# A change to a kernel

A Trainium2 kernel in raw Bass. Each change is traced through the code before it is run; then its result is given, and at the end why.

## The inputs

From the reference program:

~~~python
D_MODEL = 1024
BATCH = 1
SEQ = 512
DEPTH = 1
EPS = 1e-6
CONV_CH = 512
CONV_K = 31
N_HEADS = 8
HEAD_DIM = 64
ATT_W = N_HEADS * HEAD_DIM
N_IDX_HEADS = 4
IDX_DIM = 64
TOPK_MAX = 256
Q_BLOCK = 128
NUM_BUCKETS = 32
MAX_DISTANCE = 128
SSM_HEADS = 8
SSM_HEAD_DIM = 64
SSM_INNER = SSM_HEADS * SSM_HEAD_DIM
SSM_GROUPS = 2
SSM_STATE = 128
SSM_CONV_K = 4
SSM_XBC = SSM_INNER + 2 * SSM_GROUPS * SSM_STATE
CHUNK = 128
D_MIX = CONV_CH + ATT_W + SSM_INNER
COL_SIZES = [CONV_CH, CONV_CH,
             ATT_W, ATT_W, ATT_W,
             N_IDX_HEADS * IDX_DIM, IDX_DIM, N_IDX_HEADS,
             SSM_INNER, SSM_XBC, SSM_HEADS]
SPLITS = [int(v) for v in np.cumsum(COL_SIZES)[:-1]]
D_IN = int(sum(COL_SIZES))
D_FF = 2816
FFN_CONV_K = 3
kernel_name = "hybrid_conv_dsa_ssd_block"
_drawn_inputs = setup_inputs
def setup_inputs(seed: int = 0) -> dict:
    key = jax.random.key(seed)
    ks = jax.random.split(key, 24)
    f32 = jnp.float32
    nrm = lambda k, shape, scale: jax.random.normal(k, shape, f32) * scale
    gain = lambda k, shape: 1.0 + 0.05 * jax.random.normal(k, shape, f32)
    dt0 = jnp.exp(jax.random.uniform(ks[14], (DEPTH, SSM_HEADS), f32, math.log(1e-3), math.log(1e-1)))
    return {
        "x": jax.random.normal(ks[0], (BATCH, SEQ, D_MODEL), f32),
        "rel_bias": nrm(ks[1], (NUM_BUCKETS, N_HEADS), 0.1),
        "norm_mix_g": gain(ks[2], (DEPTH, D_MODEL)),
        "w_in": nrm(ks[3], (DEPTH, D_MODEL, D_IN), D_MODEL ** -0.5),
        "conv_dw_w": nrm(ks[4], (DEPTH, CONV_K, CONV_CH), CONV_K ** -0.5),
        "conv_dw_b": nrm(ks[5], (DEPTH, CONV_CH), 0.02),
        "conv_ln_g": gain(ks[6], (DEPTH, CONV_CH)),
        "conv_ln_b": nrm(ks[7], (DEPTH, CONV_CH), 0.02),
        "q_norm_g": gain(ks[8], (DEPTH, HEAD_DIM)),
        "k_norm_g": gain(ks[9], (DEPTH, HEAD_DIM)),
        "ssm_conv_w": nrm(ks[10], (DEPTH, SSM_CONV_K, SSM_XBC), SSM_CONV_K ** -0.5),
        "ssm_conv_b": nrm(ks[11], (DEPTH, SSM_XBC), 0.02),
        "dt_bias": dt0 + jnp.log(-jnp.expm1(-dt0)),
        "a_log": jnp.log(jax.random.uniform(ks[12], (DEPTH, SSM_HEADS), f32, 1.0, 16.0)),
        "d_skip": gain(ks[13], (DEPTH, SSM_HEADS)),
        "ssm_norm_g": gain(ks[15], (DEPTH, SSM_INNER)),
        "w_out": nrm(ks[16], (DEPTH, D_MIX, D_MODEL), D_MIX ** -0.5),
        "norm_ffn_g": gain(ks[17], (DEPTH, D_MODEL)),
        "w_up": nrm(ks[18], (DEPTH, D_MODEL, 2 * D_FF), D_MODEL ** -0.5),
        "ffn_conv_w": nrm(ks[19], (DEPTH, FFN_CONV_K, 2 * D_FF), FFN_CONV_K ** -0.5),
        "ffn_conv_b": nrm(ks[20], (DEPTH, 2 * D_FF), 0.02),
        "w_down": nrm(ks[21], (DEPTH, D_FF, D_MODEL), D_FF ** -0.5),
    }
def setup_inputs(seed=0):
    import zlib
    import numpy as np
    out = dict(_drawn_inputs(seed))
    spreads = {}
    factors = {'rel_bias': 7.377,
     'conv_dw_b': 4.379,
     'conv_ln_g': 2.891,
     'conv_ln_b': 8.0,
     'q_norm_g': 8.0,
     'k_norm_g': 8.0,
     'ssm_conv_b': 3.871,
     'd_skip': 4.747,
     'ffn_conv_b': 4.471}
    for name, (base, spread) in spreads.items():
        noise = np.random.default_rng([zlib.crc32(name.encode()), seed]).standard_normal(out[name].shape)
        drawn = base * np.exp(spread * noise) if base else spread * noise
        out[name] = __import__('jax').numpy.asarray(drawn.astype(out[name].dtype))
    for name, factor in factors.items():
        out[name] = (out[name] * factor).astype(out[name].dtype)
    return out
~~~

## The kernel

This version passes the check below. Parts that the changes do not touch are left out, as marked.

~~~python
from contextlib import ExitStack
import numpy as np
import concourse.bass as bass
from concourse import mybir
ALU = mybir.AluOpType
ACT = mybir.ActivationFunctionType
AX_X = mybir.AxisListType.X
F32 = mybir.dt.float32
F32R = mybir.dt.float32r
BF16 = mybir.dt.bfloat16
P = 128
SEQ, DM = 512, 1024
NT = SEQ // P
KD = DM // P
EPS = 1e-6
CONV_CH, CONV_K = 512, 31
NH, HD = 8, 64
NPAIR = NH // 2
NIH, ID = 4, 64
TOPK = 128
NBUCKET, MAXDIST = 32, 128
SH, SP_, SG, SK = 8, 64, 2, 4
D_FF, FK = 2816, 3
NF = D_FF // P
COLS = np.cumsum([0, CONV_CH, CONV_CH, 512, 512, 512, NIH * ID, ID, NIH, 512, 1024, SH])
C_CA, C_CG, C_Q, C_K, C_V, C_IQ, C_IK, C_IW, C_Z, C_XBC, C_DT = [int(v) for v in COLS[:-1]]
MASKED = -3.0e38
TAKEN = -3.3e38
NG = 640
R_CB, R_LG, R_LB, R_SW, R_SB, R_FB = 0, 4, 8, 12, 44, 52
R_QG, R_KG = 96, 97
R_SG = 98
N_ROW0 = 102
R_CW = N_ROW0
R_FW = R_CW + CONV_K * 4
N_PRM = R_FW + FK * 2 * NF
MIX_TILE = {"att": 4, "conv": 0, "ssm": 8}
CHUNKS = [("conv", 0), ("iq", 0), ("conv", 1)]
# ... lines 39 to 46 left out
ND = 2 * NP2
NRAW, NHI, NPART, AHEAD = 4, 3, 5, 4
NSLOT = 2
PE_MASK = LOGIT = SEGACT = True
UNIT_AT = [0, 1, 2, 3, 4, 6, 7, 9, 11, 13, 15, 17, 19, 21, 23, 25]
BF_CONSTS = 3
def bucket_onehot():
    n = np.maximum(np.arange(NG) - (P - 1), 0)
    nf = np.maximum(n, 1).astype(np.float32)
    half = NBUCKET // 2
    large = half + (np.log(nf / np.float32(half)) / np.float32(np.log(MAXDIST / half))
                    * np.float32(NBUCKET - half)).astype(np.int32)
    b = np.where(n < half, n, np.minimum(large, NBUCKET - 1))
    return (np.arange(NBUCKET)[:, None] == b[None, :]).astype(np.float32)
FILL = {6: "aa", 7: "aaa", 8: "aaa", 10: "1121", 11: "1212", 12: "31213", 14: "2131",
# ... lines 62 to 67 left out
POOL_SLOTS = {1: {15: 1, 16: 2, 21: 2, 22: 1, 23: 2, 24: 2, 29: 2, 30: 2, 31: 1, 32: 2, 33: 2,
                  34: 1, 35: 2, 36: 1, 37: 2, 38: 2, 39: 1, 40: 2, 41: 1},
              2: {43: 1, 44: 2, 45: 1, 46: 2, 47: 2, 48: 1, 49: 2, 50: 1, 51: 2, 52: 2, 53: 1,
                  54: 2, 55: 1, 56: 2, 57: 2, 58: 1, 59: 2, 60: 2, 61: 1, 62: 1}}
LN_SLOTS = (66, 66, 67, 67)
LNT_SLOTS = (69, 69, 70, 70)
CLO_SLOTS = (70, 70, 71, 71)
LATE_LO = CHUNKS.index(("out", ("att", 1)))
SSD_SLOTS = (68, 72, 76, 80)
DW_POOL = (1, 2)
POOL_COLS = 640
POOL_LO = []
def turn_banks(b):
    return 1 if 2 * P * (b + 1) <= 512 else 2
def make_plan():
    slots = [[("mg", n // 4, n % 4)] for n in range(4 * UP0)]
    front = [[] for _ in slots]
    def put(n, *steps):
        slots[n] += steps
    fill = [[] for _ in slots]
# ... lines 88 to 94 left out
    def spread(steps, a, b):
        for i, st_ in enumerate(steps):
            fill[a + i * (b - a + 1) // len(steps)].append(st_)
    at = {c: 4 * n for n, c in enumerate(CHUNKS[:UP0])}
# ... lines 99 to 176 left out
        (g, half), t = CHUNKS[c // 4][1], c % 4
        put(c + 1, ("wo", g, half, t))
    last = 4 * UP0 - 1
# ... lines 180 to 189 left out
PLAN = [("sqx", 0), ("norm", 0), ("sqx", 1), ("sqx", 2), ("norm", 1), ("sqx", 3), ("norm", 2),
        ("norm", 3), ("hTev", 0), ("hTev", 1), ("hi", 0), ("hTev", 2), ("hTev", 3), ("hTlo", 0),
        ("hTlo", 1), ("hTlo", 2), ("hTlo", 3), ("lo", 0), ("wsplit",)] + make_plan()
HT_LAST = ("hT", NT - 1, 1)
# ... lines 194 to 196 left out
    def group(*key):
        nonlocal n
        acc.append(key)
        n += 1
        step[key] = n
# ... lines 202 to 275 left out
HIGH = []
# ... lines 277 to 284 left out
FFN_BANK = [(len(ACC) + i) % 4 for i in range(4)]
ROUND0 = [(len(ACC) + i) // 4 for i in range(4)]
RING = {}
for ring, groups, first, count in (("acc", ACC, 0, 4), ("aux", AUX, 4, 3), ("out", OUT, 7, 1)):
    for n, g in enumerate(groups):
        RING[g] = (ring, n, first + n % count, n // count)
PAIR_BANK = [(7, 4), (5, 6), tuple(FFN_BANK[0:2]), tuple(FFN_BANK[2:4])]
FIRST = (("m6", 1, 0), ("m2", 0, 2), ("m4", 2, 3), ("m1", 3, 1))
SECOND = (("m5", 2, 0), ("m3", 0, 2), ("m7", 1, 1))
DRAINS = [(len(ACC) + 3 - b) // 4 for b in range(4)]
DRAINS += [sum(RING[g][2] == b for g in AUX) for b in (4, 5, 6)] + [len(OUT)]
def build(nc, x, rel_bias, norm_mix_g, w_in, conv_dw_w, conv_dw_b, conv_ln_g, conv_ln_b, q_norm_g,
          k_norm_g, ssm_conv_w, ssm_conv_b, dt_bias, a_log, d_skip, ssm_norm_g, w_out, norm_ffn_g,
          w_up, ffn_conv_w, ffn_conv_b, w_down, onehot, out):
    x, out = x[0], out[0]
    w_in, w_out, w_up, w_down = w_in[0], w_out[0], w_up[0], w_down[0]
    gdram = nc.dram_tensor("distance_table", (NH, NG), F32, kind="Internal").ap()
    wsums = nc.dram_tensor("weight_sums", (NP2 * P, 2560), F32, kind="Internal").ap()
    with ExitStack() as ctx:
        base = (nc.sbuf_base + 63) // 64 * 64
        top = [base]
        def at(name, shape, dt, offset=None):
            size = (int(np.prod(shape[1:])) * (2 if dt == BF16 else 4) + 31) // 32 * 32
            if offset is None:
                offset = top[0]
                top[0] += size
            return nc.alloc_sbuf_tensor_at(name, shape, dt, offset=offset)
        def region(kb):
            o = top[0]
            top[0] += int(kb * 1024)
            return o
        K = 1024
# ... lines 317 to 324 left out
        ones = at("ones", [P, P], F32)
        prm = at("prm", [P, N_PRM], F32)
        st = at("stats", [P, 832], F32)
        wraw = at("w_raw", [P, NSLOT, 2048], F32)
        whi = at("w_hi", [P, NSLOT, 2048], F32R)
        wlo = at("w_lo", [P, NSLOT, 2048], F32R)
        h0 = top[0]
        hhi = at("h_hi", [P, KD, SEQ], F32R)
        hlo = at("h_lo", [P, KD, SEQ], F32R)
        r2 = region(16)
        mix0 = top[0]
        r1, r3, r4, r5, r6, r7, rs = (region(kb) for kb in (16, 16, 16, 10.5, 16, 16, 8))
        x_sb = at("x_in", [P, NT, DM], F32, r2)
        xn = at("x_normed", [P, NT, DM], F32, r6)
        rows = at("param_rows", [P, 4, P], F32, rs)
        gm_row = at("gm_row", [P, DM], F32, r3)
        ws_raw = at("small_raw", [P, KD, ID + 12], F32, r4)
        ws_hi = at("small_hi", [P, KD, ID + 12], F32R, r4 + 4608)
        ws_lo = at("small_lo", [P, KD, ID + 12], F32R, r4 + 9216)
        oneh = at("onehot_sb", [NBUCKET, NG], F32, r5)
        relb = at("relb", [NBUCKET, NH], F32, r5 + 2560)
        gsb = at("gsb", [NH, NG], F32, r5 + 3 * K)
        tbias = at("tbias", [P, NH, 512], F32, r2)
        iqT = at("iqT", [P, 2, SEQ], F32, r3)
        ikT = at("ikT", [P, SEQ], F32, r3 + 4 * K)
        iwT = at("iwdtT", [P, SEQ], F32, rs + 2 * K)
# ... lines 351 to 407 left out
        MIX = {"att": (att_hi, att_lo), "conv": (conv_hi, conv_lo), "ssm": (ssm_hi, ssm_lo)}
        free = [0]
        def col(n):
            free[0] += n
            return st[:, free[0] - n:free[0]]
# ... lines 413 to 432 left out
        bank = [ctx.enter_context(nc.psum_tensor(f"bank{b}", [P, 512], F32)) for b in range(8)]
        def sem(name):
            return ctx.enter_context(nc.semaphore(name))
        s_x = [sem(f"x_landed{t}") for t in range(NT)]
        s_const, s_rows, s_small, s_hbc, s_oneh = (
            sem(n) for n in ("consts_made", "rows_landed", "small_landed",
                             "head_params_landed", "onehot_landed"))
        s_gout, s_trev, s_x2, s_yout, s_gm, s_gf = (
            sem(n) for n in ("gtable_stored", "trev_landed", "x2_landed", "y_stored",
                             "gm_row_landed", "gf_row_landed"))
        w_landed = [sem(f"w_landed{n}") for n in range(NSLOT)]
        w_hi_ready, w_lo_ready = sem("w_hi_ready"), sem("w_lo_ready")
        pool_lo_ready = sem("pool_lo_ready")
        ws_hi_ready, ws_lo_ready = sem("ws_hi_ready"), sem("ws_lo_ready")
        acc_step, aux_done, out_done = sem("acc_step"), sem("aux_done"), sem("out_done")
        drained = [sem(f"drained{b}") for b in range(8)]
        dve_step, act_step, pool_step = sem("dve_step"), sem("act_step"), sem("pool_step")
        hi_evac = sem("hi_evac")
        ssq_ready, ms_ready, rstd_ready = sem("ssq_ready"), sem("ms_ready"), sem("rstd_ready")
        xn_ready = sem("xn_ready")
        glu_ready = sem("glu_ready")
        top_step = {b: sem(f"top_step{b}") for b in (1, 2, 3)}
# ... lines 455 to 487 left out
        def ps(*key):
            return bank[RING[key][2]]
        def finished(eng, *key):
            ring, n = RING[key][:2]
            if ring in ("acc", "out"):
                eng.wait_ge(acc_step if ring == "acc" else out_done, STEP[key])
            else:
                eng.wait_ge(aux_done, n + 1)
        def evacuated(eng, *key):
            eng.wait_ge(drained[RING[key][2]], RING[key][3] + 1)
        def drain(ins, *key):
            ins.then_inc(drained[RING[key][2]], 1)
        def claim(eng, *key):
            if RING[key][3]:
                eng.wait_ge(drained[RING[key][2]], RING[key][3])
        def tap(eng, j, i):
            c = R_CW + 4 * (CONV_K - 1 - i) + j
# ... lines 505 to 511 left out
                eng.wait_ge(dw_taps[j], i)
                eng.scalar_tensor_tensor(
                    out=u_acc[:, j, i:], in0=u_in[:, j, 0:SEQ - i], scalar=w,
                    in1=u_acc[:, j, i:], op0=ALU.mult, op1=ALU.add).then_inc(dw_taps[j], 1)
        def parts_of(p):
            a = part4[:, :, :] if p % NPART == NPART - 1 else part[:, p % NPART, :, :]
            return a[:, 0, :], a[:, 1, :]
        def width(p):
            return 2048 if p < NP2 else 1536
        def part_lo(eng, c, ready):
            cols = slice(0, POOL_COLS) if ready is pool_lo_ready else \
                slice(POOL_COLS if c in POOL_LO else 0, 2048)
            eng.wait_ge(w_hi_ready, c + 1)
            slot = c % NSLOT
            eng.tensor_tensor(wlo[:, slot, cols], wraw[:, slot, cols],
                              whi[:, slot, cols].bitcast(F32), ALU.subtract).then_inc(ready, 1)
        @block.sync
        def _(sp):
            def load(c):
# ... lines 531 to 534 left out
                        sp.wait_ge(pool_lo_ready, POOL_LO.index(c - NSLOT) + 1)
                slot = wraw[:, c % NSLOT, :]
                done = w_landed[c % NSLOT]
                if what in ("iq", "xbc", "z"):
                    c0 = {"iq": C_IQ, "xbc": C_XBC, "z": C_Z}[what] + 256 * i
                    src = w_in[:, c0:c0 + 256].rearrange("(k p) n -> p k n", p=P)
                    dst = slot.rearrange("p (k n) -> p k n", k=KD)
                    for a in (0, 4):
                        sp.dma_start(dst[:, a:a + 4], src[:, a:a + 4]).then_inc(done, 16)
                elif what in ("conv", "up"):
                    w, ca, cg = (w_in, C_CA, C_CG) if what == "conv" else (w_up, 0, D_FF)
                    dst = slot.rearrange("p (k s n) -> p k s n", k=KD, s=2)
                    for s, c0 in enumerate((cg, ca)):
                        src = w[:, c0 + P * i:c0 + P * i + P].rearrange("(k p) n -> p k n", p=P)
                        sp.dma_start(dst[:, :, s], src).then_inc(done, 16)
                else:
                    if what == "out":
                        src = w_out[P * MIX_TILE[i[0]]:P * (MIX_TILE[i[0]] + 4),
                                    512 * i[1]:512 * i[1] + 512]
# ... lines 554 to 558 left out
                    for a in (0, 2):
                        sp.dma_start(dst[:, a:a + 2], src[:, a:a + 2]).then_inc(done, 16)
            def put_rows(r, v):
                sp.dma_start(rows[r % P:r % P + v.shape[0], r // P, :], v).then_inc(s_rows, 16)
            def vec(v):
                return v.rearrange("o (r c) -> (o r) c", c=P)
# ... lines 565 to 573 left out
            for w, v in enumerate((dt_bias, a_log, d_skip)):
                sp.dma_start(hbc[:, w, :], v.to_broadcast([P, SH])).then_inc(s_hbc, 16)
            put_rows(R_CB, vec(conv_dw_b))
            put_rows(R_LG, vec(conv_ln_g))
# ... lines 578 to 590 left out
            for s in PLAN:
                if s[0] == "lo" and s[1] + NSLOT < UP0 + 2:
                    load(s[1] + NSLOT)
                elif s[0] == "gtab":
# ... lines 595 to 600 left out
                    sp.wait_ge(xn_ready, NT)
                    sp.dma_start(tbias[:, :, :], src).then_inc(s_trev, 16)
                elif s == ("xt", 0):
                    for e in range(2):
# ... lines 605 to 607 left out
                elif s == ("seg", 2):
                    sp.wait_ge(xd_ready, 6 * 2)
                    sp.dma_start(gf_row[:, :], norm_ffn_g.to_broadcast([P, DM])).then_inc(s_gf, 16)
            blocks = draw[1]
            def load_blocks(j):
                sp.dma_start(blocks[:, 0:1024], w_down[bass.ds(j * P, P), :]).then_inc(s_stage, 16)
                sp.dma_start(blocks[:, 1024:2048], w_down[bass.ds(j * P + NP2 * P, P), :])\
                    .then_inc(s_stage, 16)
            def store_sums(j):
                sp.wait_ge(w_sum_ready, j * 5 + 5)
                sp.dma_start(wsums[bass.ds(j * P, P), 0:1024], w_sum[:, :]).then_inc(s_sums, 16)
                sp.dma_start(wsums[bass.ds(j * P, P), 1024:2560], blocks[:, 0:1536])\
                    .then_inc(s_sums, 16)
            def load_up(n, s):
                c = UP0 + 2 + s
                sp.wait_ge(w_lo_ready, n * 2 + (c - NSLOT + 1))
                dst = wraw[:, c % NSLOT, :].rearrange("p (k s n) -> p k s n", k=KD, s=2)
                for v, c0 in enumerate((D_FF, 0)):
                    src = w_up[:, bass.ds(n * P + (c0 + P * (1 + NP2 * s)), P)]
                    sp.dma_start(dst[:, :, v], src.rearrange("(k p) n -> p k n", p=P))\
                        .then_inc(w_landed[c % NSLOT], 16)
            load_up(0, 0)
            sp.wait_ge(acc_step, STEP[("wo", "conv", 1, NT - 1)])
# ... lines 631 to 640 left out
            def load_down(p):
# ... lines 642 to 652 left out
                if p < NP2:
                    sp.dma_start(dst[:, 0:512], w_down[r0:r0 + P, 0:512]).then_inc(done, 16)
                    sp.dma_start(dst[:, 512:2048], wsums[r0:r0 + P, 0:1536]).then_inc(done, 16)
                else:
                    sp.dma_start(dst[:, 0:1024], wsums[r0:r0 + P, 1536:2560]).then_inc(done, 16)
                    sp.dma_start(dst[:, 1024:1536], w_down[r1_:r1_ + P, 512:1024]).then_inc(done, 16)
            def store(t, half):
                f = slice(512 * half, 512 * half + 512)
                sp.dma_start(out[P * t:P * t + P, f], x2[:, t, f]).then_inc(s_yout, 16)
# ... lines 662 to 674 left out
                store(t, half)
            sp.wait_ge(s_yout, 16 * 2 * NT)
        @block.gpsimd
        def _(pool):
            n_link = [0]
            def link(ins):
                n_link[0] += 1
                ins.then_inc(pool_step, 1)
                pool.wait_ge(pool_step, n_link[0])
            link(pool.memset(ident[:, :], 0.0))
            link(pool.affine_select(out=ident[:, :], in_=ident[:, :], compare_op=ALU.not_equal,
                                    fill=1.0, base=0, pattern=[[-1, P]], channel_multiplier=1))
            link(pool.memset(half_neg, -0.5))
            link(pool.memset(ones[:, :], 1.0))
            link(pool.affine_select(out=tri[:, :], in_=ones[:, :], compare_op=ALU.is_ge, fill=0.0,
                                    base=0, pattern=[[1, P]], channel_multiplier=-1))
            link(pool.memset(neg_l[:, :], 0.0))
            link(pool.affine_select(out=neg_q[:, :], in_=neg_l[:, :], compare_op=ALU.is_ge,
                                    fill=MASKED, base=0, pattern=[[-1, P]], channel_multiplier=1))
            link(pool.affine_select(out=neg_l[:, :], in_=neg_l[:, :], compare_op=ALU.is_ge,
                                    fill=MASKED, base=0, pattern=[[1, P]], channel_multiplier=-1))
            pool.sem_inc(s_const, 1)
            def inverse_root(out_, in_, ready):
                n = out_.free_size()
                pool.tensor_tensor(out_, in_, half_neg[:, 0:n], ALU.pow).then_inc(ready, 1)
# ... lines 700 to 737 left out
                    def per_head(ap):
                        return ap.unsqueeze(2).to_broadcast([P, SH, SP_])
# ... lines 740 to 764 left out
        def _(act):
            n_link = [0]
            def link(ins):
                n_link[0] += 1
                ins.then_inc(act_step, 1)
                act.wait_ge(act_step, n_link[0])
            def high(out_, in_):
                act.activation(out_, in_, ACT.Copy).then_inc(hi_evac, 1)
            def take(dst, *key):
                finished(act, *key)
                drain(act.activation(dst, ps(*key)[:, :], ACT.Copy), *key)
            def split_hi(c):
                act.wait_ge(w_landed[c % NSLOT], 32 * (c // NSLOT + 1))
                if c >= NSLOT:
                    act.wait_ge(acc_step, STEP[("chunk", c - NSLOT)])
                act.activation(whi[:, c % NSLOT, :], wraw[:, c % NSLOT, :], ACT.Copy)\
                    .then_inc(w_hi_ready, 1)
            act.dma_start(gm_row[:, :], norm_mix_g.to_broadcast([P, DM])).then_inc(s_gm, 16)
            act.wait_ge(s_const, 1)
            act.activation(warm[:, 0:1], half_neg[:, 0:1], ACT.Square)
            def norm_hi(dst, key, t):
                for g in range(2):
                    finished(act, key, t, g)
                    high(dst[:, 4 * g:4 * g + 4, P * t:P * t + P],
                         ps(key, t, g)[:, :].rearrange("p (k q) -> p k q", k=4))
            for s in PLAN:
                k = s[0]
# ... lines 792 to 807 left out
                elif k == "wsplit":
                    act.wait_ge(s_small, 48)
                    act.activation(ws_hi[:, :, :], ws_raw[:, :, :], ACT.Copy).then_inc(ws_hi_ready, 1)
                elif k == "ev":
                    _, what, i = s
# ... lines 813 to 833 left out
                elif s == ("dt", 0):
                    act.wait_ge(nx_ready, 1)
                    act.activation(dte, dte, ACT.Exp).then_inc(dte_ready, 1)
                    act.wait_ge(s_hbc, 48)
                    act.activation(aneg, hbc[:, 1, :], ACT.Exp).then_inc(dte_ready, 1)
                elif s == ("dt", 1):
                    act.wait_ge(dtu_ready, 1)
                    act.activation(dtl, dtu, ACT.Ln).then_inc(dtl_ready, 1)
                elif k == "hi":
                    split_hi(s[1])
                elif k == "idx":
                    _, b, h = s
                    i = (b - 1) * NIH + h
                    W = P * (b + 1)
                    finished(act, *s)
                    if i >= 2:
                        act.wait_ge(relu_used, i - 1)
                    act.activation(relu[:, i % 2, 0:W], ps(*s)[:, 0:W], ACT.Relu,
                                   scale=ID ** -0.5 * NIH ** -0.5)\
                        .then_inc(drained[RING[s][2]], 1)
                elif k == "qkev":
                    _, what, t = s
# ... lines 856 to 861 left out
                    act.activation(sqs[:, i % 2, :], ps(what, t)[:, :], ACT.Square)\
                        .then_inc(drained[RING[(what, t)][2]], 1)
                elif k == "qkT":
                    dst, g = (qT, R_QG) if s[1] == "q" else (kT, R_KG)
# ... lines 866 to 888 left out
                elif k == "share":
                    u = s[1]
                    W = P * (u // NPAIR + 1)
# ... lines 892 to 896 left out
                elif k == "evT":
                    _, u, b, e = s
                    W = P * (b + 1)
# ... lines 900 to 979 left out
                elif k == "lnT":
# ... lines 981 to 988 left out
                    act.activation(conv_hi[:, j, :].rearrange("p (t q) -> p t q", t=NT), v,
                                   ACT.Copy).then_inc(chi_ready, 1)
            act.wait_ge(s_const, 1)
            act.activation(warm[:, 1:2], half_neg[:, 0:1], ACT.Silu)
            def up_two(n, pair=False, last=False):
                for s in range(2):
                    c = UP0 + s + 1
                    if last and s == 1:
                        act.wait_ge(d_landed[0], 32)
                    else:
                        act.wait_ge(w_landed[c % NSLOT], n * 32 + 32 * (c // NSLOT + 1))
                    act.wait_ge(acc_step, n * 4 + (STEP0 + 2 * s))
                    act.activation(whi[:, c % NSLOT, :], wraw[:, c % NSLOT, :], ACT.Copy)\
                        .then_inc(w_hi_ready, 1)
                    act.wait_ge(gg_ready, n * 2 + (s + 1))
                    for v in range(2):
# ... lines 1005 to 1019 left out
                    if pair and s == 0:
# ... lines 1021 to 1025 left out
                        act.activation(hi[:, :, 768:1024], g_raw[:, bass.ds(n + (NP2 - 1), 1), 256:512],
                                       ACT.Copy).then_inc(ghi_ready, 1)
            def down_hi(p):
                act.wait_ge(d_landed[p % NRAW], 32 * (p // NRAW + 1))
                if p == 2:
                    act.wait_ge(acc_step, STEP0 + 2 * NF)
                else:
                    act.wait_ge(pair_done, p - NHI + 1)
                act.activation(dhi[p % NHI][:, 0:width(p)], draw[p % NRAW][:, 0:width(p)], ACT.Copy)\
                    .then_inc(w_hi_ready, 1)
            def parts_hi(p):
                act.wait_ge(g_sum_ready, 2 * p + 2)
                if p == AHEAD:
                    act.wait_ge(acc_step, STEP0 + 2 * NF)
                else:
                    act.wait_ge(pair_done, p - NPART + 1)
                hi, sums = parts_of(p)[0], gsum[p % 2]
                n = 768 if p < NP2 else 512
                act.activation(hi[:, 0:n], sums[:, 0:n], ACT.Copy).then_inc(ghi_ready, 1)
                plain = g_raw[:, p + NP2, 256:512] if p < NP2 else g_raw[:, p - NP2, 0:256]
                act.activation(hi[:, n:n + 256], plain, ACT.Copy).then_inc(ghi_ready, 1)
            up_two(0)
            with act.Fori(1, AHEAD + 1) as n:
# ... lines 1049 to 1052 left out
            act.activation(dhi[1][:, 1024:2048], draw[1][:, 1024:2048], ACT.Copy)\
                .then_inc(w_hi_ready, 1)
            for p in range(2, ND):
                down_hi(p)
                if AHEAD <= p + 2 < ND:
                    parts_hi(p + 2)
                if p == NP2 + 1:
                    for n, b in enumerate(PAIR_BANK[1] + PAIR_BANK[2]):
                        act.wait_ge(m_done, 2 + n + 1)
                        act.activation(kept[:, n, :], bank[b][:, :], ACT.Copy).then_inc(m_kept, 1)
        @block.vector
        def _(dve):
            n_link = [0]
            def link(ins):
                n_link[0] += 1
                ins.then_inc(dve_step, 1)
                dve.wait_ge(dve_step, n_link[0])
            def wait_high(key):
                dve.wait_ge(hi_evac, HIGH.index(key) + 1)
            def norm_lo(key, t):
                for g in range(2):
                    dve.wait_ge(hi_evac, HIGH.index((key, t, g)) + 1)
                    c = (slice(None), slice(4 * g, 4 * g + 4), slice(P * t, P * t + P))
                    drain(dve.tensor_tensor(hlo[c], ps(key, t, g)[:, :]
                                            .rearrange("p (k q) -> p k q", k=4),
                                            hhi[c].bitcast(F32), ALU.subtract), key, t, g)
            for s in PLAN:
                k = s[0]
                if k == "sqx":
                    t = s[1]
                    c = ssq[:, t:t + 1]
                    dve.wait_ge(ssq_ready, t + 1)
                    dve.tensor_scalar(c, c, 1.0 / DM, EPS, ALU.mult, ALU.add).then_inc(ms_ready, 1)
                elif k == "norm":
                    t = s[1]
                    if t == 0:
                        dve.wait_ge(s_gm, 16)
                    dve.wait_ge(rstd_ready, t + 1)
                    dve.scalar_tensor_tensor(out=xn[:, t, :], in0=x_sb[:, t, :],
                                             scalar=rstd[:, t:t + 1], in1=gm_row[:, :],
                                             op0=ALU.mult, op1=ALU.mult).then_inc(xn_ready, 1)
                elif k == "hTlo":
                    norm_lo("hT", s[1])
                elif k == "wsplit":
                    dve.tensor_scalar(ident_b[:, :], ident[:, :], 1.0, None, ALU.mult)\
                        .then_inc(bf_ready, 1)
                    dve.tensor_scalar(neg_qb[:, :], neg_q[:, :], 1.0, None, ALU.mult)\
                        .then_inc(bf_ready, 1)
                    dve.tensor_scalar(neg_lb[:, :], neg_l[:, :], 1.0, None, ALU.mult)\
                        .then_inc(bf_ready, 1)
                    dve.wait_ge(ws_hi_ready, 1)
# ... lines 1104 to 1130 left out
                    link(dve.scalar_tensor_tensor(out=dtv, in0=dtx, scalar=0.0, in1=dtv,
                                                  op0=ALU.max, op1=ALU.add))
                    dve.wait_ge(dte_ready, 2)
                    dve.scalar_tensor_tensor(
                        out=dta.rearrange("p (t h) -> p t h", h=SH),
                        in0=dtv.rearrange("p (t h) -> p t h", h=SH), scalar=-1.0,
                        in1=aneg.unsqueeze(1).to_broadcast([P, NT, SH]), op0=ALU.mult,
                        op1=ALU.mult).then_inc(dta_ready, 1)
                elif k == "lo":
                    part_lo(dve, s[1], w_lo_ready)
                elif k == "glu":
                    j = s[1]
                    evacuated(dve, "ca", j)
                    evacuated(dve, "cg", j)
                    dve.scalar_tensor_tensor(out=u_in[:, j, :], in0=u_acc[:, j, :], scalar=1.0,
                                             in1=u_in[:, j, :], op0=ALU.add, op1=ALU.mult)\
                        .then_inc(glu_ready, 1)
                elif k == "dw" and s[1] not in DW_POOL:
                    tap(dve, *s[1:])
                elif k == "idx":
                    _, b, h = s
                    i = (b - 1) * NIH + h
                    W = P * (b + 1)
# ... lines 1154 to 1176 left out
                elif k == "sel":
                    b = s[1]
                    W = P * (b + 1)
# ... lines 1180 to 1196 left out
                elif k == "qkn":
# ... lines 1198 to 1202 left out
                    dve.tensor_tensor(v3, v3, rqk[:, NH * i:NH * i + NH].unsqueeze(2)
                                      .to_broadcast([P, NH, HD]), ALU.mult).then_inc(qkn_ready, 1)
                elif k == "logit":
                    _, u, b, hp = s
                    W = P * (b + 1)
# ... lines 1208 to 1396 left out
            def weight_sums(j):
                b11, b12, b21, b22 = (draw[1][:, 512 * k:512 * k + 512] for k in range(4))
                dve.wait_ge(s_stage, j * 32 + 32)
                dve.tensor_tensor(w_sum[:, 0:512], b11, b12, ALU.add).then_inc(w_sum_ready, 1)
                dve.tensor_tensor(w_sum[:, 512:1024], b11, b21, ALU.subtract)\
                    .then_inc(w_sum_ready, 1)
                dve.tensor_tensor(b11, b11, b22, ALU.add).then_inc(w_sum_ready, 1)
                dve.tensor_tensor(b12, b12, b22, ALU.subtract).then_inc(w_sum_ready, 1)
                dve.tensor_tensor(b21, b21, b22, ALU.add).then_inc(w_sum_ready, 1)
            def up_two(n, pair=False, last=False):
                for s in range(2):
                    c = UP0 + s + 1
                    dve.wait_ge(w_hi_ready, n * 2 + (c + 1))
                    dve.tensor_tensor(wlo[:, c % NSLOT, :], wraw[:, c % NSLOT, :],
                                      whi[:, c % NSLOT, :].bitcast(F32), ALU.subtract)\
# ... lines 1412 to 1443 left out
                    if last and s == 1:
                        dve.wait_ge(w1_hi_ready, 1)
                        dve.tensor_tensor(dlo[1][:, 0:1024], draw[1][:, 0:1024],
                                          dhi[1][:, 0:1024].bitcast(F32), ALU.subtract)\
                            .then_inc(w1_lo_ready, 1)
                        dve.wait_ge(w_hi_ready, DN0 + 2)
                        dve.tensor_tensor(dlo[1][:, 1024:2048], draw[1][:, 1024:2048],
                                          dhi[1][:, 1024:2048].bitcast(F32), ALU.subtract)\
# ... lines 1452 to 1467 left out
            def down_lo(p):
                dve.wait_ge(w_hi_ready, DN0 + p + 1)
                f = slice(0, width(p))
                dve.tensor_tensor(dlo[p % NHI][:, f], draw[p % NRAW][:, f],
                                  dhi[p % NHI][:, f].bitcast(F32), ALU.subtract)\
                    .then_inc(w_lo_ready, 1)
# ... lines 1474 to 1492 left out
            def parts_lo(p):
                dve.wait_ge(ghi_ready, 2 * p + 2)
                hi, lo = parts_of(p)
                n = 768 if p < NP2 else 512
                dve.tensor_tensor(lo[:, 0:n], gsum[p % 2][:, 0:n], hi[:, 0:n].bitcast(F32),
                                  ALU.subtract).then_inc(glo_ready, 1)
                plain = g_raw[:, p + NP2, 256:512] if p < NP2 else g_raw[:, p - NP2, 0:256]
                dve.tensor_tensor(lo[:, n:n + 256], plain, hi[:, n:n + 256].bitcast(F32),
                                  ALU.subtract).then_inc(glo_ready, 1)
            added, n_added = {}, [0]
            def add_to(t, half, term, op):
                if (t, half) in added:
                    dve.wait_ge(x_added, added[(t, half)])
                n_added[0] += 1
                added[(t, half)] = n_added[0]
                c = x2[:, t, 512 * half:512 * half + 512]
                dve.tensor_tensor(c, c, term, op).then_inc(x_added, 1)
# ... lines 1510 to 1561 left out
        def _(pe):
            def product(o, terms, first=True, last=True):
                n = len(terms)
                for i, (whi_, wlo_, mhi, mlo) in enumerate(terms):
                    for q, (a, b) in enumerate(((whi_, mhi), (whi_, mlo), (wlo_, mhi))):
                        ins = pe.matmul(o, a, b, start=first and i == 0 and q == 0,
                                        stop=last and i == n - 1 and q == 2)
                return ins
            def turn(o, in_):
                n = in_.shape[0]
                return pe.transpose(o, in_, ident[0:n, 0:n])
            def channels(c, v, o, ks, f=slice(0, SEQ)):
                h, l = (w[:, c % NSLOT, :].rearrange("p (k s n) -> p k s n", k=KD, s=2)
                        for w in (whi, wlo))
                return product(o, [(h[:, kk, v], l[:, kk, v], hhi[:, kk, f], hlo[:, kk, f])
                                   for kk in ks], first=ks[0] == 0, last=ks[-1] == KD - 1)
            def first_pass(w, h, first, last, f=slice(0, SEQ)):
                w = w[:, 0, :].rearrange("p (k s n) -> p k s n", k=KD, s=2)
                for v in range(2):
                    for kk in range(KD):
                        ins = pe.matmul(ps("cg" if v == 0 else "ca", 0)[:, f], w[:, kk, v], h[:, kk, f],
                                        start=first and kk == 0, stop=last and kk == KD - 1)
                    if last:
                        ins.then_inc(acc_step, 1)
            def turn_norm(src, key, t):
                for g in range(2):
                    if key == "h2T":
                        pe.wait_ge(x2n_ready if g else x2s_ready, t + 1)
                    claim(pe, key, t, g)
                    for kk in range(4):
                        ins = turn(ps(key, t, g)[:, P * kk:P * kk + P],
                                   src[:, t, P * (4 * g + kk):P * (4 * g + kk) + P])
                    ring = RING[(key, t, g)][0]
                    ins.then_inc({"acc": acc_step, "aux": aux_done, "out": out_done}[ring], 1)
            for s in PLAN:
                k = s[0]
                if k == "norm":
                    if s[1] == 0:
                        pe.wait_ge(s_const, 1)
                    pe.wait_ge(xn_ready, s[1] + 1)
                    turn_norm(xn, "hT", s[1])
                elif k == "h2":
                    turn_norm(x2n, "h2T", s[1])
                elif k == "up0":
                    _, part, v = s
                    for t in (2 * part, 2 * part + 1):
                        for g in range(2):
                            evacuated(pe, "h2T", t, g)
# ... lines 1610 to 1625 left out
                elif k == "small":
                    pe.wait_ge(ws_lo_ready, 1)
                    claim(pe, "ik", 0)
                    product(ps("ik", 0)[0:ID + 12, :],
                            [(ws_hi[:, kk, :], ws_lo[:, kk, :], hhi[:, kk, :], hlo[:, kk, :])
                             for kk in range(KD)]).then_inc(aux_done, 1)
                elif k == "iwT":
                    evacuated(pe, "ik", 0)
# ... lines 1634 to 1639 left out
                elif k == "gtab":
                    pe.wait_ge(s_oneh, 32)
                    for i in range(2):
                        claim(pe, "gt", i)
                        n = 512 if i == 0 else NG - 512
                        pe.matmul(ps("gt", i)[0:NH, 0:n], relb[:, :], oneh[:, 512 * i:512 * i + n],
                                  start=True, stop=True).then_inc(aux_done, 1)
                elif k == "mg":
                    _, c, q = s
                    what, i = CHUNKS[c]
                    if c == 0:
                        if q == 0:
                            pe.wait_ge(w_hi_ready, 1)
                            claim(pe, "cg", 0)
                            claim(pe, "ca", 0)
                            for half in range(2):
                                pe.wait_ge(hi_evac, HIGH.index(("hT", 2 * half + 1, 1)) + 1)
                                first_pass(whi, hhi, half == 0, False,
                                           slice(256 * half, 256 * half + 256))
                        elif q == 1:
                            for t in range(NT):
                                for g in range(2):
                                    evacuated(pe, "hT", t, g)
                            first_pass(whi, hlo, False, False)
                        elif q == 2:
                            pe.wait_ge(w_lo_ready, 1)
                            if c in POOL_LO:
                                pe.wait_ge(pool_lo_ready, 1)
                            first_pass(wlo, hhi, False, True)
                        continue
                    if q == 0:
                        pe.wait_ge(w_lo_ready, c + 1)
                        if c in POOL_LO:
# ... lines 1673 to 1710 left out
                elif k == "idx":
# ... lines 1712 to 1716 left out
                    pe.matmul(ps(*s)[:, 0:P * (b + 1)], iqT[r, h // 2, P * b:P * b + P],
                              ikT[r, 0:P * (b + 1)], start=True, stop=True).then_inc(aux_done, 1)
                elif k == "qkT":
                    tok = q_tok if s[1] == "q" else k_tok
# ... lines 1721 to 1725 left out
                elif k == "score":
# ... lines 1727 to 1729 left out
                    W = P * (b + 1)
# ... lines 1731 to 1739 left out
                    for e in range(2):
                        r = slice(HD * e, HD * e + HD)
                        pe.matmul(ps("score", u, e)[:, 0:W], qT[r, hp, P * b:P * b + P],
                                  kT[r, hp, 0:W], start=False, stop=True).then_inc(aux_done, 1)
                elif k == "turn":
                    _, u, b, hp, bank_ = s
                    W = P * (b + 1)
# ... lines 1747 to 1871 left out
            for v in range(2):
                pe.wait_ge(drained[FFN_BANK[2 + v]], ROUND0[2 + v])
                channels(UP0 + 1, v, bank[FFN_BANK[2 + v]][:, :], range(KD)).then_inc(acc_step, 1)
            with pe.Fori(0, NF // 2 - 1) as n:
                for s in range(2):
                    c = UP0 + s
                    pe.wait_ge(w_lo_ready, n * 2 + (c + 3))
                    for v in range(2):
                        i = 2 * s + v
                        pe.wait_ge(drained[FFN_BANK[i]], n + (ROUND0[i] + 1))
                        channels(c, v, bank[FFN_BANK[i]][:, :], range(KD)).then_inc(acc_step, 1)
            def part_product(p, m, w_col, g_col, t, first, last):
                g_hi, g_lo = parts_of(p)
                q = slice(256 * g_col + P * t, 256 * g_col + P * t + P)
                f = slice(512 * w_col, 512 * w_col + 512)
                return product(bank[PAIR_BANK[m][t]][:, :],
                               [(g_hi[:, q], g_lo[:, q], dhi[p % NHI][:, f], dlo[p % NHI][:, f])],
                               first=first, last=last)
            def pair_ready(p):
                if p == 1:
                    pe.wait_ge(w1_lo_ready, 1)
                else:
                    pe.wait_ge(w_lo_ready, DN0 + p + 1)
                pe.wait_ge(glo_ready, 2 * p + 3)
# ... lines 1896 to 1930 left out
_INS = ["x", "rel_bias", "norm_mix_g", "w_in", "conv_dw_w", "conv_dw_b", "conv_ln_g", "conv_ln_b",
        "q_norm_g", "k_norm_g", "ssm_conv_w", "ssm_conv_b", "dt_bias", "a_log", "d_skip",
        "ssm_norm_g", "w_out", "norm_ffn_g", "w_up", "ffn_conv_w", "ffn_conv_b", "w_down"]
def kernel(**inputs):
    import concourse.bacc as bacc
    from concourse.bass_utils import run_bass_kernel_spmd
    nc = bacc.Bacc("TRN2", target_bir_lowering=False, num_devices=1)
    arrays = {f"in_{n}": np.ascontiguousarray(inputs[n]) for n in _INS}
    arrays["in_onehot"] = bucket_onehot()
    args = [nc.dram_tensor(n, a.shape, mybir.dt.from_np(a.dtype), kind="ExternalInput").ap()
            for n, a in arrays.items()]
    out = nc.dram_tensor("out_x", (1, SEQ, DM), F32, kind="ExternalOutput").ap()
    build(nc, *args, out)
    r = run_bass_kernel_spmd(nc, [arrays], core_ids=[0])
    return r.results[0]["out_x"]
~~~

## The check

Each version is built for the chip and then run in the instruction-level simulator with its race detector on. The run must end, and the outputs must be finite and agree with the reference within bounds. A version can fail by a data race, a semaphore race, a deadlock, NaN or inf, wrong values, a read of memory that it has not written, or a refusal by the build. The simulator fills memory that was never written with NaN and refuses most reads of bytes that still belong to an earlier tile.

## Change 1, to the kernel above

~~~diff
--- before.py
+++ after.py
@@ -75,6 +75,7 @@
 LATE_LO = CHUNKS.index(("out", ("att", 1)))
 SSD_SLOTS = (68, 72, 76, 80)
 DW_POOL = (1, 2)
+WARM = (4, 10)
 POOL_COLS = 640
 POOL_LO = []
 def turn_banks(b):
@@ -293,6 +294,7 @@
 SECOND = (("m5", 2, 0), ("m3", 0, 2), ("m7", 1, 1))
 DRAINS = [(len(ACC) + 3 - b) // 4 for b in range(4)]
 DRAINS += [sum(RING[g][2] == b for g in AUX) for b in (4, 5, 6)] + [len(OUT)]
+GM_BANKS = [RING["hT", NT - 1, 0][2], RING["hT", NT - 2, 1][2]]
 def build(nc, x, rel_bias, norm_mix_g, w_in, conv_dw_w, conv_dw_b, conv_ln_g, conv_ln_b, q_norm_g,
           k_norm_g, ssm_conv_w, ssm_conv_b, dt_bias, a_log, d_skip, ssm_norm_g, w_out, norm_ffn_g,
           w_up, ffn_conv_w, ffn_conv_b, w_down, onehot, out):
@@ -338,6 +340,7 @@
         xn = at("x_normed", [P, NT, DM], F32, r6)
         rows = at("param_rows", [P, 4, P], F32, rs)
         gm_row = at("gm_row", [P, DM], F32, r3)
+        gm_line = at("gm_line", [1, DM], F32, r3 + 4 * DM)
         ws_raw = at("small_raw", [P, KD, ID + 12], F32, r4)
         ws_hi = at("small_hi", [P, KD, ID + 12], F32R, r4 + 4608)
         ws_lo = at("small_lo", [P, KD, ID + 12], F32R, r4 + 9216)
@@ -442,6 +445,8 @@
                              "gm_row_landed", "gf_row_landed"))
         w_landed = [sem(f"w_landed{n}") for n in range(NSLOT)]
         w_hi_ready, w_lo_ready = sem("w_hi_ready"), sem("w_lo_ready")
+        gate_landed, gate_hi_ready = sem("first_gate_landed"), sem("first_gate_hi_ready")
+        ones_made, gm_spread, gm_row_ready = sem("ones_made"), sem("gm_spread"), sem("gm_row_ready")
         pool_lo_ready = sem("pool_lo_ready")
         ws_hi_ready, ws_lo_ready = sem("ws_hi_ready"), sem("ws_lo_ready")
         acc_step, aux_done, out_done = sem("acc_step"), sem("aux_done"), sem("out_done")
@@ -518,6 +523,8 @@
             return a[:, 0, :], a[:, 1, :]
         def width(p):
             return 2048 if p < NP2 else 1536
+        def first_part(w, s):
+            return w[:, 0, :].rearrange("p (k s n) -> p k s n", k=KD, s=2)[:, :, s]
         def part_lo(eng, c, ready):
             cols = slice(0, POOL_COLS) if ready is pool_lo_ready else \
                 slice(POOL_COLS if c in POOL_LO else 0, 2048)
@@ -541,6 +548,13 @@
                     dst = slot.rearrange("p (k n) -> p k n", k=KD)
                     for a in (0, 4):
                         sp.dma_start(dst[:, a:a + 4], src[:, a:a + 4]).then_inc(done, 16)
+                elif c == 0:
+                    dst = slot.rearrange("p (k s n) -> p k s n", k=KD, s=2)
+                    src = w_in[:, C_CG:C_CG + P].rearrange("(k p) n -> p k n", p=P)
+                    sp.dma_start(dst[:, :, 0], src).then_inc(gate_landed, 16)
+                    src = w_in[:, C_CA:C_CA + P].rearrange("(k p) n -> p k n", p=P)
+                    for a in (0, 4):
+                        sp.dma_start(dst[:, a:a + 4, 1], src[:, a:a + 4]).then_inc(done, 16)
                 elif what in ("conv", "up"):
                     w, ca, cg = (w_in, C_CA, C_CG) if what == "conv" else (w_up, 0, D_FF)
                     dst = slot.rearrange("p (k s n) -> p k s n", k=KD, s=2)
@@ -681,11 +695,12 @@
                 n_link[0] += 1
                 ins.then_inc(pool_step, 1)
                 pool.wait_ge(pool_step, n_link[0])
+            link(pool.memset(ones[:, :], 1.0))
+            pool.sem_inc(ones_made, 1)
             link(pool.memset(ident[:, :], 0.0))
             link(pool.affine_select(out=ident[:, :], in_=ident[:, :], compare_op=ALU.not_equal,
                                     fill=1.0, base=0, pattern=[[-1, P]], channel_multiplier=1))
             link(pool.memset(half_neg, -0.5))
-            link(pool.memset(ones[:, :], 1.0))
             link(pool.affine_select(out=tri[:, :], in_=ones[:, :], compare_op=ALU.is_ge, fill=0.0,
                                     base=0, pattern=[[1, P]], channel_multiplier=-1))
             link(pool.memset(neg_l[:, :], 0.0))
@@ -779,7 +794,7 @@
                     act.wait_ge(acc_step, STEP[("chunk", c - NSLOT)])
                 act.activation(whi[:, c % NSLOT, :], wraw[:, c % NSLOT, :], ACT.Copy)\
                     .then_inc(w_hi_ready, 1)
-            act.dma_start(gm_row[:, :], norm_mix_g.to_broadcast([P, DM])).then_inc(s_gm, 16)
+            act.dma_start(gm_line[:, :], norm_mix_g).then_inc(s_gm, 16)
             act.wait_ge(s_const, 1)
             act.activation(warm[:, 0:1], half_neg[:, 0:1], ACT.Square)
             def norm_hi(dst, key, t):
@@ -840,7 +855,12 @@
                     act.wait_ge(dtu_ready, 1)
                     act.activation(dtl, dtu, ACT.Ln).then_inc(dtl_ready, 1)
                 elif k == "hi":
-                    split_hi(s[1])
+                    if s[1] == 0:
+                        act.wait_ge(gate_landed, 16)
+                        act.activation(first_part(whi, 0), first_part(wraw, 0), ACT.Copy)\
+                            .then_inc(gate_hi_ready, 1)
+                    else:
+                        split_hi(s[1])
                 elif k == "idx":
                     _, b, h = s
                     i = (b - 1) * NIH + h
@@ -1076,6 +1096,10 @@
                     drain(dve.tensor_tensor(hlo[c], ps(key, t, g)[:, :]
                                             .rearrange("p (k q) -> p k q", k=4),
                                             hhi[c].bitcast(F32), ALU.subtract), key, t, g)
+            for g in range(2):
+                dve.wait_ge(gm_spread, g + 1)
+                dve.tensor_copy(gm_row[:, 512 * g:512 * g + 512], bank[GM_BANKS[g]][:, :])\
+                    .then_inc(gm_row_ready, 1)
             for s in PLAN:
                 k = s[0]
                 if k == "sqx":
@@ -1086,11 +1110,14 @@
                 elif k == "norm":
                     t = s[1]
                     if t == 0:
-                        dve.wait_ge(s_gm, 16)
+                        dve.wait_ge(gm_row_ready, 2)
                     dve.wait_ge(rstd_ready, t + 1)
                     dve.scalar_tensor_tensor(out=xn[:, t, :], in0=x_sb[:, t, :],
                                              scalar=rstd[:, t:t + 1], in1=gm_row[:, :],
                                              op0=ALU.mult, op1=ALU.mult).then_inc(xn_ready, 1)
+                elif s == ("hi", 0):
+                    dve.wait_ge(w_landed[0], 32)
+                    dve.tensor_copy(first_part(whi, 1), first_part(wraw, 1)).then_inc(w_hi_ready, 1)
                 elif k == "hTlo":
                     norm_lo("hT", s[1])
                 elif k == "wsplit":
@@ -1137,6 +1164,8 @@
                         in1=aneg.unsqueeze(1).to_broadcast([P, NT, SH]), op0=ALU.mult,
                         op1=ALU.mult).then_inc(dta_ready, 1)
                 elif k == "lo":
+                    if s[1] == 0:
+                        dve.wait_ge(gate_hi_ready, 1)
                     part_lo(dve, s[1], w_lo_ready)
                 elif k == "glu":
                     j = s[1]
@@ -1575,9 +1604,9 @@
                         for w in (whi, wlo))
                 return product(o, [(h[:, kk, v], l[:, kk, v], hhi[:, kk, f], hlo[:, kk, f])
                                    for kk in ks], first=ks[0] == 0, last=ks[-1] == KD - 1)
-            def first_pass(w, h, first, last, f=slice(0, SEQ)):
+            def first_pass(w, h, first, last, f=slice(0, SEQ), parts=(0, 1)):
                 w = w[:, 0, :].rearrange("p (k s n) -> p k s n", k=KD, s=2)
-                for v in range(2):
+                for v in parts:
                     for kk in range(KD):
                         ins = pe.matmul(ps("cg" if v == 0 else "ca", 0)[:, f], w[:, kk, v], h[:, kk, f],
                                         start=first and kk == 0, stop=last and kk == KD - 1)
@@ -1597,6 +1626,19 @@
                 k = s[0]
                 if k == "norm":
                     if s[1] == 0:
+                        def idle_product():
+                            pe.matmul(bank[RING[HT_LAST][2]][:, 0:P], ones[:, :], ones[:, :],
+                                      start=True, stop=True)
+                        pe.wait_ge(ones_made, 1)
+                        for _ in range(WARM[0]):
+                            idle_product()
+                        pe.wait_ge(s_gm, 16)
+                        for g in range(2):
+                            pe.matmul(bank[GM_BANKS[g]][:, :], ones[0:1, :],
+                                      gm_line[0:1, 512 * g:512 * g + 512],
+                                      start=True, stop=True).then_inc(gm_spread, 1)
+                        for _ in range(WARM[1]):
+                            idle_product()
                         pe.wait_ge(s_const, 1)
                     pe.wait_ge(xn_ready, s[1] + 1)
                     turn_norm(xn, "hT", s[1])
@@ -1649,18 +1691,23 @@
                     what, i = CHUNKS[c]
                     if c == 0:
                         if q == 0:
-                            pe.wait_ge(w_hi_ready, 1)
+                            pe.wait_ge(gate_hi_ready, 1)
                             claim(pe, "cg", 0)
                             claim(pe, "ca", 0)
                             for half in range(2):
+                                f = slice(256 * half, 256 * half + 256)
                                 pe.wait_ge(hi_evac, HIGH.index(("hT", 2 * half + 1, 1)) + 1)
-                                first_pass(whi, hhi, half == 0, False,
+                                first_pass(whi, hhi, half == 0, False, f, parts=(0,))
+                                if half == 0:
+                                    pe.wait_ge(w_hi_ready, 1)
+                                first_pass(whi, hhi, half == 0, False, f, parts=(1,))
+                        elif q == 1:
+                            for half in range(2):
+                                for t in (2 * half, 2 * half + 1):
+                                    for g in range(2):
+                                        evacuated(pe, "hT", t, g)
+                                first_pass(whi, hlo, False, False,
                                            slice(256 * half, 256 * half + 256))
-                        elif q == 1:
-                            for t in range(NT):
-                                for g in range(2):
-                                    evacuated(pe, "hT", t, g)
-                            first_pass(whi, hlo, False, False)
                         elif q == 2:
                             pe.wait_ge(w_lo_ready, 1)
                             if c in POOL_LO:
~~~

### Trace

1. The hunks in order.
- `WARM = (4, 10)`: counts of warm-up products.
- `GM_BANKS`: the banks of `("hT",3,0)` and `("hT",2,1)`.
- `gm_line` [1,1024] F32 at `r3 + 4096`.
- Five semaphores: `gate_landed`, `gate_hi_ready`, `ones_made`, `gm_spread`, `gm_row_ready`.
- `first_part`: a view of slot 0, half s.
- `load`: chunk 0 becomes one gate DMA on `gate_landed` and two on `done`.
- Pool: `ones` is made first, then `ones_made`.
- ACT: loads one row of gains; `("hi",0)` converts only half 0 and increments `gate_hi_ready`.
- DVE: copies two banks to `gm_row`; `("hi",0)` converts half 1 and increments `w_hi_ready`; `lo` 0 waits for `gate_hi_ready`.
- PE: `first_pass` takes `parts`; idle products, gain products, new waits in `mg` 0.

2. Space and shape of `gm_line`. `gm_row` takes 4096 bytes from `r3`; `gm_line` takes the next 4096 bytes of a 16 KiB region. `norm_mix_g` is (1,1024), so the DMA shapes agree. `ikT` at `r3 + 4*K` is the same place, used later. Its data comes from the "small" product, which PE issues after the gain products, and the Trainium skill (TensorE) states that matmuls start and complete in program order. The reads of `gm_line` are therefore over before `ikT` can be written from that product. Other tensors placed in `r3` may be in the omitted allocations.

3. Are `ones` written before PE reads them? `link(pool.memset(ones...))` waits for `pool_step`, and only then does `pool.sem_inc(ones_made, 1)` run. PE has `pe.wait_ge(ones_made, 1)`. The later `affine_select` into `tri` only reads `ones`. The moved memset is waited for by its own `link`, so `tri` is served too.

4. Gain row. ACT issues the DMA before its `s_const` wait, and PE waits `s_gm` 16. Product g has K=1: `ones[0:1,:]` against 512 gains, one bank wide, fp32, so each partition receives 1.0 × gain. DVE waits `gm_spread` 1, copies, then 2, copies. `norm` 0 waits `gm_row_ready` 2. Both increments come from PE in order, then from DVE. `s_gm` at 16 is one DMA complete.

5. PSUM banks. Could the ten idle products strike a bank that DVE is copying? They write `RING[HT_LAST]`, `("hT",3,1)`; DVE reads the banks of `("hT",3,0)` and `("hT",2,1)`. The ring is acc 0-3, aux 4-6, out 7; the group lists are partly left out, so distinctness is not shown in print. Eight hT groups and eight banks allow it, but the assignment must not be guessed. Before the real turn of a GM bank, PE waits `xn_ready` 1; DVE gives that after both copies, so the read precedes the overwrite. The idle bank is next written by PE itself, in program order, with a transpose.

6. Deadlock at the start? DVE waits for PE; PE needs Pool (`ones_made`) and the ACT queue's DMA (`s_gm`), neither of which needs DVE. PE then waits `s_const` and `xn_ready`. At `("hi",0)` DVE waits `w_landed[0]` 32, which comes from SP's `load(0)` with 2 × 16. There is no cycle in the printed lines.

7. Counts of `w_landed[0]`. Chunk 0 gives 32, as before, because the gate's 16 went to `gate_landed`. Chunk 2 expects `32 * (2 // 2 + 1)` = 64, which matches. Shapes `dst[:, a:a+4, 1]` and `src[:, a:a+4]` are both [128,4,128].

8. First pass. For half 0 PE runs v=0 on 0:256 after `gate_hi_ready`, waits `w_hi_ready` 1, and runs v=1; then half 1 runs both. `start` is true only for half 0, kk 0, so the bank's bits are cleared once, and columns 256:512 meet clear bits and are overwritten. In q 1 the `hlo` pass is cut into halves, each after its four `evacuated` waits, all with start false. In q 2 the default `parts` still gives two `acc_step` increments. The sums are unchanged.

9. Conversions. DVE `tensor_copy` from F32 to F32R writes half 1, ACT Copy half 0. `part_lo` subtracts what was actually stored, so hi plus lo is consistent. It needs both: `gate_hi_ready` 1 (and through it the gate DMA) and `w_hi_ready` 1. Can that last wait be trusted?

10. Who increments `w_hi_ready`? Before, every early increment came from ACT's `split_hi`, in FIFO order: value 1 meant chunk 0. Now increment one is meant to be DVE's `tensor_copy(first_part(whi, 1), ...)`, and increment two is ACT's in `split_hi(1)`. What holds ACT's `hi` 1 behind DVE's copy? `split_hi(1)` waits `w_landed[1]` 32 only; `c >= NSLOT` is 1 >= 2, false, so there is no `acc_step` wait. Chunk 1's DMAs have their own semaphore.

11. ACT's earlier steps. After `hi` 0 it does `hTev` 2 and 3, which need PE's turns, which need `xn_ready` up to 4. DVE's `norm` 3 precedes its `("hi",0)`, so this does not order ACT after the copy. `wsplit` on ACT waits `s_small` 48, a DMA. The rest before `("hi",1)` lies in `make_plan`, partly left out. PE needs `w_lo_ready` 2 at slot 4, which needs `hi` 1, so `hi` 1 belongs to slots 0 to 3 or so. An evacuation of the small product placed earlier on ACT would order it, through `ws_lo_ready`; no printed line places one there.

12. Consequence if unordered: ACT finishes `hi` 1 before DVE's copy, and `w_hi_ready` is 1. `part_lo(0)` on DVE then passes its wait although DVE's own copy need not be complete; the Trainium skill (VectorE) says program order does not make a same-engine read after write safe. PE's `pe.wait_ge(w_hi_ready, 1)` can also be met by ACT's increment, though PE's claims on drained banks may order it after DVE. `lo` 1 waits 2, and needs both, so it is sound. Later waits have both counted.

13. Weighing. The arithmetic, counts, gain row and warm-up products hold as far as printed. The weak place is `w_hi_ready`, now raised by two engines, with a wait for value 1 that either increment can meet; no printed wait ties `split_hi(1)` to DVE's copy. Only an omitted plan step could tie it. The forecast is a semaphore race at `w_hi_ready`, with real uncertainty from the omitted placement of `("hi",1)`.

Verdict before the run: it fails with a semaphore race (chance of passing: 42 in 100).

### Result

The version failed with a semaphore race.

~~~text
SemaphoreRace: DVE (I-1939) waits for semaphore $117 w_hi_ready >= 1, which can be met by DVE (I-1920) (incremented it to 1) and also by Activation (I-768) (incremented it to 2): on hardware the wait may pass after either.
~~~

## Trying a fix

Steps 10 and 12 found it: semaphore $117 `w_hi_ready` >= 1 is the wait of I-1939, likely `part_lo(0)`; I-1920 is DVE's half-1 copy, I-768 likely ACT's `split_hi(1)`. That increment is made to follow the copy's.

~~~diff
--- before.py
+++ after.py
@@ -861,4 +861,6 @@
                             .then_inc(gate_hi_ready, 1)
                     else:
+                        if s[1] == 1:
+                            act.wait_ge(w_hi_ready, 1)
                         split_hi(s[1])
                 elif k == "idx":
~~~

ACT's next `w_hi_ready` increment now follows DVE's copy, so every wait for 1 counts only that copy, and totals stay unchanged. DVE reaches the copy after `norm` 3 and needs only `w_landed[0]` at 32; ACT's chunk 1 conversion is not among its needs, so no cycle is visible. The remaining risk is a second fault hidden so far, in the warm-up banks or in other tensors placed over `gm_line`. Chance of passing: 85 in 100.

The patched version passed the check.

The run confirms that one wait ahead of `split_hi(1)` clears the race under this check, with no second fault; the patched version was not run on a chip. It cures the fault, and, because the increment rides on the instruction, ACT's chunk 1 conversion now waits for DVE's half of chunk 0 too; a semaphore of its own for DVE's half would leave that conversion free.

## Why change 1 failed

An increment that a `>=` wait did not count is safe when ordered after the wait or after the increments that the wait counted; ACT's increment, the one to 2 in the message, was ordered after neither and can meet the wait too. Before the change the early printed increments all came from ACT's `split_hi`, whose queue is strict FIFO by the Trainium skill (TensorE), so value 1 meant chunk 0.

Chip harm is unclear (not run). Eight `hTlo` subtractions stand between DVE's copy and its reader, and the skill (VectorE) measured one intervening DVE op as enough. PE's `pe.wait_ge(w_hi_ready, 1)` could pass on ACT's increment with half 1 unwritten, unless `claim` orders it; the deciding ring rounds and the slot of `("hi", 1)` are not printed.

The trace in hindsight. The forecast was right, and step 10 decided it. Step 12's "DVE's own copy need not be complete" leaves out that PLAN puts `hTlo` 0 to 3, two subtractions each, so eight DVE ops, before `lo` 0; the page it cites measured one intervening op as removing the stale read. Steps 11 and 12 rested on the left-out plan and on unprinted ring rounds, and step 5 left the bank assignment open. The result settles that no left-out step orders ACT's increment after DVE's copy well enough for the checker. The patched version keeps the same warm-up banks, so step 5's doubt closes for the simulator too.

To carry over. When a change moves one increment of a counting semaphore to another engine, check each wait on it: if increments from both engines can reach the value with nothing ordering them, order the increment that the wait does not count after the ones that it counts, or after the wait itself, or give the moved producer its own semaphore.
